# A change to a kernel

A Trainium2 kernel in Tile for eight cores. Each change is traced through the code before it is run; then its result is given, and at the end why.

## The inputs

From the reference program:

~~~python
D_MODEL = 2048
BATCH = 1
SEQ = 256
DEPTH = 1
CHUNK = 64
N_META = 16
CONV_WIDTH = D_MODEL // 2
CONV_GROUPS = 8
CONV_KERNEL = 31
HEAD_DIM = 128
N_DELTA_HEADS = (D_MODEL // 2) // HEAD_DIM
DELTA_WIDTH = N_DELTA_HEADS * HEAD_DIM
SHORT_CONV = 4
MIX_WIDTH = CONV_WIDTH + DELTA_WIDTH
N_GROUPS = 4
EXPERTS_PER_GROUP = 8
N_EXPERTS = N_GROUPS * EXPERTS_PER_GROUP
TOP_K = 2
D_EXPERT = 512
EPS = 1e-6
IN_COLS = 2 * CONV_WIDTH + 4 * DELTA_WIDTH + 2 * N_DELTA_HEADS
kernel_name = 'hybrid_conformer_deltanet_hmoe'
_drawn_inputs = setup_float32
def setup_float32(seed: int = 0) -> dict:
    key = jax.random.key(0)
    ks = jax.random.split(key, 24)
    f32 = jnp.float32
    def nrm(k, shape, scale):
        return jax.random.normal(k, shape, f32) * scale
    dt = jnp.exp(jax.random.uniform(ks[9], (DEPTH, N_DELTA_HEADS), f32, math.log(1e-3), math.log(1e-1)))
    return {
        'x': nrm(ks[0], (BATCH, SEQ, D_MODEL), 1.0),
        'meta': nrm(ks[1], (N_META, D_MODEL), 1.0),
        'attn_norm': 1.0 + nrm(ks[2], (DEPTH, D_MODEL), 0.02),
        'w_in': nrm(ks[3], (DEPTH, D_MODEL, IN_COLS), D_MODEL ** -0.5),
        'conv_dw_w': nrm(ks[4], (DEPTH, CONV_KERNEL, CONV_WIDTH), CONV_KERNEL ** -0.5),
        'conv_dw_b': nrm(ks[5], (DEPTH, CONV_WIDTH), 0.02),
        'conv_ln_g': 1.0 + nrm(ks[6], (DEPTH, CONV_WIDTH), 0.02),
        'conv_ln_b': nrm(ks[7], (DEPTH, CONV_WIDTH), 0.02),
        'short_conv_w': nrm(ks[8], (DEPTH, SHORT_CONV, 3 * DELTA_WIDTH), SHORT_CONV ** -0.5),
        'a_log': jnp.log(jax.random.uniform(ks[10], (DEPTH, N_DELTA_HEADS), f32, 1.0, 16.0)),
        'dt_bias': dt + jnp.log(-jnp.expm1(-dt)),
        'delta_norm_g': 1.0 + nrm(ks[11], (DEPTH, HEAD_DIM), 0.02),
        'w_out': nrm(ks[12], (DEPTH, MIX_WIDTH, D_MODEL), MIX_WIDTH ** -0.5),
        'ffn_norm': 1.0 + nrm(ks[13], (DEPTH, D_MODEL), 0.02),
        'w_group': nrm(ks[14], (DEPTH, D_MODEL, N_GROUPS), D_MODEL ** -0.5),
        'b_group': nrm(ks[15], (DEPTH, N_GROUPS), 0.01),
        'w_router': nrm(ks[16], (DEPTH, D_MODEL, N_EXPERTS), D_MODEL ** -0.5),
        'b_router': nrm(ks[17], (DEPTH, N_EXPERTS), 0.01),
        'w_gate': nrm(ks[18], (DEPTH, N_EXPERTS, D_MODEL, D_EXPERT), D_MODEL ** -0.5),
        'w_up': nrm(ks[19], (DEPTH, N_EXPERTS, D_MODEL, D_EXPERT), D_MODEL ** -0.5),
        'w_down': nrm(ks[20], (DEPTH, N_EXPERTS, D_EXPERT, D_MODEL), D_EXPERT ** -0.5),
        'final_norm': 1.0 + nrm(ks[21], (D_MODEL,), 0.02),
    }
def setup_float32(seed=0):
    import zlib
    import numpy as np
    out = dict(_drawn_inputs(seed))
    spreads = {}
    factors = {'attn_norm': 3.403,
     'conv_ln_g': 12.531,
     'conv_ln_b': 24.536,
     'delta_norm_g': 3.714,
     'ffn_norm': 2.875,
     'b_group': 177.141,
     'b_router': 5.294,
     'final_norm': 21.144,
     'conv_dw_b': 3.368}
    for name, (base, spread) in spreads.items():
        noise = np.random.default_rng([zlib.crc32(name.encode()), seed]).standard_normal(out[name].shape)
        drawn = base * np.exp(spread * noise) if base else spread * noise
        out[name] = jnp.asarray(drawn.astype(out[name].dtype))
    for name, factor in factors.items():
        out[name] = (out[name] * factor).astype(out[name].dtype)
    return out
def setup_inputs():
    return {k: jnp.asarray(v).astype(jnp.bfloat16) for k, v in setup_float32(0).items()}
~~~

## The kernel

This version passes the check below. Parts that the changes do not touch are left out, as marked.

~~~python
import numpy as np
import ml_dtypes
from concourse import mybir
import concourse.bass as bass
F32 = mybir.dt.float32
F16 = mybir.dt.float16
BF16 = mybir.dt.bfloat16
I32 = mybir.dt.int32
U32 = mybir.dt.uint32
ACT = mybir.ActivationFunctionType
ALU = mybir.AluOpType
AX = mybir.AxisListType
ALL8 = [list(range(8))]
S8 = ("core_a", "core_b", "hbm")
EPS = 1e-6
C = 128
NSL = 4 * C
NOSYNC = mybir.DependencyInfo(mybir.DependencyClass.NoSync, mybir.DependencyReason.DATA)
SYNC = mybir.DependencyInfo(mybir.DependencyClass.Sync, mybir.DependencyReason.DATA)
def input_shard_spec():
    return {
        "w_gate": (None, S8, None, None),
# ... lines 23 to 34 left out
def kernel(tc, ins, outs):
# ... lines 36 to 39 left out
    pid_act = nc.scalar.partition_id()
    pid_dve = nc.vector.partition_id()
    def bc(ap, shape):
        return ap.broadcast_to(shape)
    ptab = nc.inline_tensor((4.0 * np.arange(8)).astype(np.float32).reshape(8, 1), name="pidtab")
    cst = tc.alloc_tile_pool(name="cst", bufs=1)
    wpool = tc.alloc_tile_pool(name="wpool", bufs=7)
    late = tc.alloc_tile_pool(name="late", bufs=1)
    ptp = tc.alloc_tile_pool(name="ptp", bufs=2, space=bass.MemoryType.PSUM)
    pmm = tc.alloc_tile_pool(name="pmm", bufs=4, space=bass.MemoryType.PSUM)
    pbk = tc.alloc_tile_pool(name="pbk", bufs=2, space=bass.MemoryType.PSUM)
    mx = tc.alloc_tile_pool(name="mx", bufs=1)
    def ps(shape, dt=F32, name="mm"):
        return pmm.tile(shape, dt, tag="mm", name=name)
    def pst_(shape, dt=F32, name="tp"):
        return ptp.tile(shape, dt, tag="tp", name=name)
    def slot16(name):
        return wpool.tile([128, 8192], BF16, tag="ws", name=name)
# ... lines 58 to 63 left out
    junkm = sC[0:16, 6144:8192]
    uh = sD[:, 0:4352].bitcast(F16).rearrange("p (j t) -> p j t", j=16)
    dsc = sD[:, 4352:5888].rearrange("p (k c) -> p k c", k=12)
    ul = sE[:, 0:4352].bitcast(F16).rearrange("p (j t) -> p j t", j=16)
# ... lines 68 to 70 left out
    R_AN, R_SC = 0, 16
    R_FN, R_CW, R_CB, R_LG, R_LB, R_NG, R_FS = 28, 44, 75, 76, 77, 78, 79
    NV = 81
    vecA = mx.tile([28, 128], BF16, name="vecA")
    vecB = mx.tile([53, 128], BF16, name="vecB")
    sy.dma_start(out=xm, in_=ins["meta"][:, :])
    s.dma_start(out=vecA[0:16, :], in_=ins["attn_norm"][0].rearrange("(j p) -> j p", p=128))
    for q in range(3):
        s.dma_start(out=vecA[16 + 4 * q:20 + 4 * q, :],
                    in_=ins["short_conv_w"][0, :, bass.ds(pid_act * 128 + 1024 * q, 128)])
    sy.dma_start(out=xt[:, 0, :], in_=ins["x"][0, 0:128, :])
    sy.dma_start(out=xt[:, 1, :], in_=ins["x"][0, 128:256, :])
    wbd = mx.tile([128, 16, 16], BF16, name="wbd")
    with nc.allow_non_contiguous_dma(reason="gate columns"):
        sy.dma_start(out=wbd[:], in_=ins["w_in"][0, :, 6144:6160].rearrange("(j p) c -> p j c", p=128))
    adt = cst.tile([128, 2], BF16, name="adt")
    GA, GB, Q, K, V, Z = range(6)
    def load_seg(sg):
        sy.dma_start(out=win[sg],
                     in_=ins["w_in"][0, :, bass.ds(pid_sp * 128 + 1024 * sg, 128)].rearrange("(j p) c -> p j c", p=128))
    load_seg(K)
    sy.dma_start(out=adt[:, 0:1], in_=ins["a_log"][0].partition_broadcast(128))
    sy.dma_start(out=adt[:, 1:2], in_=ins["dt_bias"][0].partition_broadcast(128))
    sy.dma_start(out=vecB[16:47, :], in_=ins["conv_dw_w"][0])
    sy.dma_start(out=vecB[47:48, :], in_=ins["conv_dw_b"][:, :])
    sy.dma_start(out=vecB[48:49, :], in_=ins["conv_ln_g"][:, :])
    sy.dma_start(out=vecB[49:50, :], in_=ins["conv_ln_b"][:, :])
    sy.dma_start(out=vecB[50:51, :], in_=ins["delta_norm_g"][:, :])
    sy.dma_start(out=vecB[0:16, :], in_=ins["ffn_norm"][0].rearrange("(j p) -> j p", p=128))
    sy.dma_start(out=vecB[51:53, :],
                 in_=ins["ffn_norm"][0, bass.ds(pid_sp * 256, 256)].rearrange("(j p) -> j p", p=128))
    for sg in [GB, GA, V, Q, Z]:
        load_seg(sg)
    pid4 = cst.tile([128, 1], F32, name="pid4")
    sy.dma_start(out=pid4[:], in_=ptab[bass.ds(pid_sp, 1), 0].partition_broadcast(128))
    wo = late.tile([128, 16, 256], BF16, tag="b8a", name="wo")
    wor = ins["w_out"][0].rearrange("(k p) d -> p k d", p=128)
    sy.dma_start(out=wo[:, 8:16, :], in_=wor[:, 8:16, :])
    sy.dma_start(out=wo[:, 0:8, :], in_=wor[:, 0:8, :])
    xres = late.tile([128, 2, 256], BF16, name="xres")
    sy.dma_start(out=xres[:], in_=ins["x"][0, :, bass.ds(pid_sp * 256, 256)].rearrange("(b p) d -> p b d", p=128))
    wrb = late.tile([128, 2, 36], BF16, name="wrb")
    sy.dma_start(out=wrb[:, :, 0:4], in_=ins["w_group"][0].rearrange("(j p) c -> p j c", p=128))
    sy.dma_start(out=wrb[:, :, 4:36], in_=ins["w_router"][0].rearrange("(j p) c -> p j c", p=128))
    biasb = late.tile([128, 36], BF16, name="biasb")
# ... lines 116 to 118 left out
    def wload(out_, in_):
        d = sy.dma_start(out=out_, in_=in_)
        if len(chain) >= 3:
            tc.add_manual_dep(d.ins, chain[-3], SYNC, reason="bounded prefetch")
        chain.append(d.ins.name)
    def load_gu(name, e):
        w = slot16(f"{name}{e}")[:].rearrange("p (j f) -> p j f", j=16)
        for h in range(4):
            wload(w[:, 4 * h:4 * h + 4, :], ins[name][0, e, 512 * h:512 * h + 512, :].rearrange("(j p) f -> p j f", p=128))
        return w
    def load_dn(n):
        w = slot16(f"wd{n}")[:].rearrange("p (e j f) -> p e j f", e=4, j=4)
        for e in range(4):
            wload(w[:, e], ins["w_down"][0, e, :, 512 * n:512 * n + 512].rearrange("(j p) f -> p j f", p=128))
        return w
    WG, WU = [None] * 4, [None] * 4
# ... lines 135 to 137 left out
    def inorder(r):
        if last_pe[0] is not None:
            tc.add_manual_dep(r.ins, last_pe[0], NOSYNC, reason="PE order")
        last_pe[0] = r.ins.name
        return r
    def mm(out_, lhsT, rhs, start=True, stop=True):
        return inorder(pe.matmul(out_, lhsT=lhsT, rhs=rhs, start=start, stop=stop))
    def tr(out_, in_, ident):
        return inorder(pe.transpose(out_, in_, ident))
    def psb(shape, dt=F32, name="bk"):
        return pbk.tile(shape, dt, tag="bk", name=name)
    onef = cst.tile([128, 128], F32, name="onef")
    g.memset(onef[:], 1.0)
    idf = cst.tile([128, 128], F32, name="idf")
    idb = cst.tile([128, 128], BF16, name="idb")
    id16 = cst.tile([128, 128], F16, name="id16")
    for t_ in (idb, idf, id16):
        g.affine_select(out=t_[:], in_=onef[:], pattern=[[-1, 128]], compare_op=ALU.is_equal, fill=0.0, base=0, channel_multiplier=1)
    upf = cst.tile([128, 128], F32, name="upf")
    g.affine_select(out=upf[:], in_=onef[:], pattern=[[1, 128]], compare_op=ALU.is_ge, fill=0.0, base=0, channel_multiplier=-1)
    zf = mx.tile([128, 128], F32, tag="zt", bufs=1, name="zf")
    g.memset(zf[:], 0.0)
    neg = mx.tile([128, 128], F32, name="neg")
    g.affine_select(out=neg[:], in_=zf[:], pattern=[[1, 128]], compare_op=ALU.is_ge, fill=-1e30, base=0, channel_multiplier=-1)
    pos = mx.tile([128, 128], F32, name="pos")
    g.affine_select(out=pos[:], in_=zf[:], pattern=[[-1, 128]], compare_op=ALU.is_ge, fill=1e30, base=-1, channel_multiplier=1)
    bd = {b: mx.tile([128, 128], F16, name=f"bd{b}") for b in (16, 32, 64)}
    sel_tmp = mx.tile([128, 128], F32, tag="zt", bufs=1, name="sel_tmp")
# ... lines 166 to 171 left out
    bdsu = mx.tile([128, 128], F32, name="bdsu")
# ... lines 173 to 175 left out
    DM = {}
    for b, hi, lo in ((32, bd[32], bd[16]), (64, bd[64], bd[32])):
        DM[b] = mx.tile([128, 128], F16, name=f"dm{b}")
        g.tensor_tensor(out=DM[b][:], in0=lo[:], in1=hi[:], op=ALU.subtract)
    DM[128] = mx.tile([128, 128], F16, name="dm128")
    g.tensor_scalar(out=DM[128][:], in0=bd[64][:], scalar1=-1.0, scalar2=None, op0=ALU.add)
    nbd16 = mx.tile([128, 128], F16, name="nbd16")
    g.tensor_scalar(out=nbd16[:], in0=bd[16][:], scalar1=-1.0, scalar2=None, op0=ALU.mult)
    onem = cst.tile([128, 128], F32, name="onem")
    v.memset(onem[:], 1.0 / 128.0)
    oneb = cst.tile([128, 128], BF16, name="oneb")
    v.memset(oneb[:], 1.0)
    mhalf = cst.tile([128, 272], F32, name="mhalf")
    v.memset(mhalf[:], -0.5)
    def rsq(dst, src, scale, eps, shape, nm):
        x = cst.tile(shape, F32, name=nm + "x")
        v.tensor_scalar(out=x[:], in0=src, scalar1=scale, scalar2=eps, op0=ALU.mult, op1=ALU.add)
        g.tensor_tensor(out=dst, in0=x[:], in1=mhalf[:, 0:shape[1]], op=ALU.pow)
    def rsq_wide(dst, p, eps):
        v.tensor_scalar(out=dst, in0=p, scalar1=eps, scalar2=None, op0=ALU.add)
        g.tensor_tensor(out=dst, in0=dst, in1=mhalf[:, 0:dst.shape[1]], op=ALU.pow)
    s.preload_act_table_set("exp_and_others")
    ss = mx.tile([128, 3], F32, name="ss")
    v.memset(ss[:, 0:1], 0.0)
    s.activation(out=junkm, in_=xm, func=ACT.Square, accum_out=ss[0:16, 0:1])
    for b in range(2):
        v.tensor_tensor_reduce(out=junk[:, b, :], in0=xt[:, b, :], in1=xt[:, b, :], scale=1.0, scalar=0.0,
                               op0=ALU.mult, op1=ALU.add, accum_out=ss[:, 1 + b:2 + b])
    vc = cst.tile([128, NV], F32, name="vc")
    pvA = psb([128, 28], BF16, name="pvA")
    tr(pvA[:], vecA[:], idb[0:28, 0:28])
    s.activation(out=vc[:, 0:28], in_=pvA[:], func=ACT.Copy)
    for k in (4, 5, 6, 7, 0, 1, 2, 3, 8, 9, 10, 11):
        g.tensor_scalar(out=dsc[:, k, :], in0=idb[:], scalar1=vc[:, R_SC + k:R_SC + k + 1], scalar2=None, op0=ALU.mult)
    pts = []
    for q in range(6):
        nj = 3 if q < 5 else 1
        pt = (ps if q < 4 else pst_)([128, 3, 272], BF16, name=f"pt{q}")
        for jj in range(nj):
            j = 3 * q + jj
            for b in range(2):
                tr(pt[:, jj, 16 + 128 * b:144 + 128 * b], xt[:, b, 128 * j:128 * j + 128], idb[:])
            tr(pt[:, jj, 0:16], xm[:, 128 * j:128 * j + 128], idb[0:16, 0:16])
            s.activation(out=uh[:, j, :], in_=pt[:, jj, :], func=ACT.Copy, scale=vc[:, j:j + 1])
            pts.append(pt[:, jj, :])
    rc = mx.tile([128, 3], F32, name="rc")
    rsq(rc[:], ss[:], 1.0 / 2048, EPS, [128, 3], "r1")
    dr = mx.tile([128, 272], F32, tag="w1", bufs=1, name="dr")
    v.tensor_scalar(out=dr[:, 0:16], in0=idf[:, 0:16], scalar1=rc[:, 0:1], scalar2=None, op0=ALU.mult)
    for b in range(2):
        v.tensor_scalar(out=dr[:, 16 + 128 * b:144 + 128 * b], in0=idf[:], scalar1=rc[:, b + 1:b + 2], scalar2=None, op0=ALU.mult)
    OFF = [0, 16, 144]
    pbd = psb([128, 3, 16], name="pbd")
    for b in range(3):
        for j in range(16):
            mm(pbd[:, b, :], uh[:, j, OFF[b]:OFF[b] + 128], wbd[:, j, :], start=(j == 0), stop=(j == 15))
    def inproj(sg, two, p):
        for j in range(16):
            yield lambda j=j: mm(p[:], win[sg][:, j, :], uh[:, j, :], start=(j == 0), stop=(j == 15 and not two))
        if two:
            for j in range(16):
                yield lambda j=j: mm(p[:], win[sg][:, j, :], ul[:, j, :], start=False, stop=(j == 15))
    def run(it):
        for f in it:
            f()
    pK = psb([128, 272], name="pinK")
    run(inproj(K, False, pK))
    prb = pst_([128, 272], name="prb")
    mm(prb[:], onef[:], dr[:])
    rB = xE[:, 0:272]
    s.activation(out=rB[:], in_=prb[:], func=ACT.Copy)
    bg = mx.tile([128, 3, 16], F32, name="bg")
    v.tensor_tensor(out=bg[:], in0=pbd[:], in1=bc(rc[:].unsqueeze(2), [128, 3, 16]), op=ALU.mult)
    adf = mx.tile([128, 2], F32, name="adf")
    v.tensor_copy(adf[:], adt[:])
    bdt = mx.tile([128, 2, 3], F32, name="bdt")
    v.tensor_copy(bdt[:, 1, :], bg[:, :, bass.ds(pid_dve + 8, 1)].rearrange("p b c -> p (b c)"))
    v.tensor_copy(bdt[:, 0, :], bg[:, :, bass.ds(pid_dve, 1)].rearrange("p b c -> p (b c)"))
    m16 = mx.tile([128, 1], F32, name="m16")
    g.tensor_copy(m16[:], bd[16][:, 0:1])
    nega = mx.tile([128, 1], F32, name="nega")
    s.activation(out=nega[:], in_=adf[:, 0:1], func=ACT.Exp)
    t1 = mx.tile([128, 3], F32, name="t1")
    s.activation(out=t1[:], in_=bdt[:, 1, :], func=ACT.Abs, bias=adf[:, 1:2])
    t2 = mx.tile([128, 3], F32, name="t2")
    s.activation(out=t2[:], in_=t1[:], func=ACT.Exp, scale=-1.0)
    beta = mx.tile([128, 3], F32, name="beta")
    s.activation(out=beta[:], in_=bdt[:, 0, :], func=ACT.Tanh, scale=0.5)
    t3 = mx.tile([128, 3], F32, name="t3")
    s.activation(out=t3[:], in_=t2[:], func=ACT.Ln, bias=1.0)
    gl = mx.tile([128, 3], F32, name="gl")
    v.tensor_scalar(out=gl[:], in0=bdt[:, 1, :], scalar1=adf[:, 1:2], scalar2=0.0, op0=ALU.add, op1=ALU.max)
    v.tensor_tensor(out=gl[:], in0=gl[:], in1=t3[:], op=ALU.add)
    v.tensor_scalar(out=gl[:], in0=gl[:], scalar1=nega[:], scalar2=-1.0, op0=ALU.mult, op1=ALU.mult)
    v.tensor_scalar(out=gl[:, 0:1], in0=gl[:, 0:1], scalar1=m16[:], scalar2=None, op0=ALU.mult)
    v.tensor_scalar(out=beta[:], in0=beta[:], scalar1=0.5, scalar2=0.5, op0=ALU.mult, op1=ALU.add)
    v.tensor_scalar(out=beta[:, 0:1], in0=beta[:, 0:1], scalar1=m16[:], scalar2=None, op0=ALU.mult)
    def short_pp(p, qi):
        pp = mx.tile([128, 275], F16, name=f"pp{qi}")
        g.memset(pp[:, 0:3], 0.0)
        v.tensor_tensor(out=pp[:, 3:275], in0=p[:], in1=rB[:], op=ALU.mult)
        return pp
    def short_conv(c, pp, qi):
        for k in range(4):
            yield lambda k=k: mm(c[:], dsc[:, 4 * qi + k, :], pp[:, k:k + 272], start=(k == 0), stop=(k == 3))
    def short_silu(c, qi):
        th = mx.tile([128, 272], F32, tag="th", bufs=2, name=f"th{qi}")
        s.activation(out=th[:], in_=c[:], func=ACT.Tanh, scale=0.5)
        y = mx.tile([128, 272], F16, name=f"y{qi}")
        v.scalar_tensor_tensor(out=y[:], in0=th[:], scalar=1.0, in1=c[:], op0=ALU.add, op1=ALU.mult)
        return y
    NPE = 17
    T_PE = list(range(0, NPE))
    T_DV = list(range(NPE, 25))
    T_PO = list(range(25, 31))
    res = {}
    def ul_part(j0, j1):
        for j in range(j0, j1):
            v.scalar_tensor_tensor(out=ul[:, j, :], in0=pts[j], scalar=vc[:, j:j + 1], in1=uh[:, j, :], op0=ALU.mult, op1=ALU.subtract)
    def bulk_gen():
        pB = psb([128, 272], name="pinGB")
        yield from inproj(GB, True, pB)
        bB = mx.tile([128, 272], F32, name="bB")
        v.tensor_tensor(out=bB[:], in0=pB[:], in1=rB[:], op=ALU.mult)
        s.activation(out=bB[:], in_=bB[:], func=ACT.Tanh, scale=0.5)
        pA = psb([128, 272], name="pinGA")
        yield from inproj(GA, True, pA)
        aB = mx.tile([128, 272], F32, tag="w1", bufs=1, name="aB")
        v.tensor_tensor(out=aB[:], in0=pA[:], in1=rB[:], op=ALU.mult)
        y32 = xE[:, 272:558]
        g.memset(y32[:, 0:14], 0.0)
        v.scalar_tensor_tensor(out=y32[:, 14:286], in0=bB[:], scalar=1.0, in1=aB[:], op0=ALU.add, op1=ALU.mult)
        yhi = mx.tile([128, 286], BF16, name="yhi")
        ylo = mx.tile([128, 286], BF16, name="ylo")
        s.activation(out=yhi[:], in_=y32[:], func=ACT.Copy)
        g.tensor_tensor(out=ylo[:], in0=y32[:], in1=yhi[:], op=ALU.subtract)
        cb2 = mx.tile([128, 1], F32, name="cb2")
        v.tensor_scalar(out=cb2[:], in0=vc[:, R_CB:R_CB + 1], scalar1=2.0, scalar2=None, op0=ALU.mult)
        accD = mx.tile([128, 256], F32, name="accD")
        accP = mx.tile([128, 256], F32, name="accP")
        for i, k in enumerate(T_PO):
            w = vc[:, R_CW + k:R_CW + k + 1]
            if i == 0:
                g.tensor_scalar(out=accP[:], in0=y32[:, k:k + 256], scalar1=w, scalar2=None, op0=ALU.mult)
            else:
                tmpP = mx.tile([128, 256], F32, tag="tmpP", bufs=2, name=f"tmpP{k}")
                s.activation(out=tmpP[:], in_=y32[:, k:k + 256], func=ACT.Copy, scale=w)
                g.tensor_tensor(out=accP[:], in0=accP[:], in1=tmpP[:], op=ALU.add)
        res.update(y32=y32, accD=accD, accP=accP, cb2=cb2)
        pV = psb([128, 272], name="pinV")
# ... lines 326 to 340 left out
        zr = mx.tile([128, 256], F32, name="zr")
        v.tensor_tensor(out=zr[:], in0=pZ_[:, 16:272], in1=rB[:, 16:272], op=ALU.mult)
        tz = mx.tile([128, 256], F32, name="tz")
        s.activation(out=tz[:], in_=zr[:], func=ACT.Tanh, scale=0.5)
        dv_taps(6, len(T_DV))
        hng = mx.tile([128, 1], F32, name="hng")
        v.tensor_scalar(out=hng[:], in0=vc[:, R_NG:R_NG + 1], scalar1=0.5, scalar2=None, op0=ALU.mult)
        zg = mx.tile([128, 256], F32, name="zg")
        v.scalar_tensor_tensor(out=zg[:], in0=tz[:], scalar=1.0, in1=zr[:], op0=ALU.add, op1=ALU.mult)
        g.tensor_scalar(out=zg[:], in0=zg[:], scalar1=hng[:], scalar2=None, op0=ALU.mult)
        res["zg"] = zg
        pcv = psb([128, 256], name="pcv")
        n = 0
        for t in (yhi, ylo):
            for k in T_PE:
                yield lambda k=k, t=t, n=n: mm(pcv[:], dcw[k], t[:, k:k + 256], start=(n == 0), stop=(n == 2 * NPE - 1))
                n += 1
        res["pcv"] = pcv
    def dv_taps(a, b):
        for i in range(a, b):
            k = T_DV[i]
            w = vc[:, R_CW + k:R_CW + k + 1]
            if i == 0:
                v.tensor_scalar(out=res["accD"][:], in0=res["y32"][:, k:k + 256], scalar1=w, scalar2=res["cb2"][:], op0=ALU.mult, op1=ALU.add)
            else:
                v.scalar_tensor_tensor(out=res["accD"][:], in0=res["y32"][:, k:k + 256], scalar=w, in1=res["accD"][:], op0=ALU.mult, op1=ALU.add)
    bulk = bulk_gen()
    def fill(n):
        for _ in range(n):
            f = next(bulk, None)
            if f is None:
                return
            f()
# ... lines 374 to 379 left out
    sqk = mx.tile([128, 272], BF16, name="sqk")
    s.activation(out=sqk[:], in_=yk[:], func=ACT.Square, scale=0.5)
    ul_part(6, 12)
    fill(4)
    pgc = pst_([128, 3], name="pgc")
    mm(pgc[:], upf[:], gl[:])
    gc = mx.tile([128, 3], F32, name="gc")
    s.activation(out=gc[:], in_=pgc[:], func=ACT.Copy)
    pgb = ps([128, 3, 128], name="pgb")
    pbb = ps([128, 3, 128], name="pbb")
    for b in range(3):
        mm(pgb[:, b, :], bc(gl[:, b:b + 1], [128, 128]), upf[:])
    fill(2)
    pss = pst_([128, 272], name="pssk")
    mm(pss[:], oneb[:], sqk[:])
    rk = xE[:, 558:830]
    rsq_wide(rk[:], pss[:], EPS)
    kT = mx.tile([128, 272], F16, name="kT")
    v.scalar_tensor_tensor(out=kT[:], in0=yk[:], scalar=0.5, in1=rk[:], op0=ALU.mult, op1=ALU.mult)
    for b in range(3):
        mm(pbb[:, b, :], bc(beta[:, b:b + 1], [128, 128]), idf[:])
    df = mx.tile([128, 3, 128], F32, tag="ua", bufs=1, name="df")
    v.tensor_tensor(out=df[:], in0=pgb[:], in1=bc(gc[:].unsqueeze(2), [128, 3, 128]), op=ALU.subtract)
    decT = xD[:, 0:384].rearrange("p (b c) -> p b c", b=3)
    decS = mx.tile([128, 3, 128], F32, name="decS")
    v.tensor_tensor(out=decS[:], in0=df[:], in1=bc(pos[:].unsqueeze(1), [128, 3, 128]), op=ALU.max)
    v.tensor_tensor(out=decT[:], in0=df[:], in1=bc(neg[:].unsqueeze(1), [128, 3, 128]), op=ALU.min)
    s.activation(out=decS[:], in_=decS[:], func=ACT.Exp, scale=-1.0)
    s.activation(out=decT[:], in_=decT[:], func=ACT.Exp)
    DS = mx.tile([128, 3, 128], F32, tag="ua", bufs=1, name="DS")
    v.tensor_tensor(out=DS[:], in0=decS[:], in1=bc(beta[:].unsqueeze(2), [128, 3, 128]), op=ALU.mult)
    DS16 = xD[:, 768:1152].rearrange("p (b c) -> p b c", b=3)
    g.tensor_tensor(out=DS16[:], in0=DS[:], in1=bc(nbd16[:].unsqueeze(1), [128, 3, 128]), op=ALU.mult)
    dT16 = mx.tile([128, 3, 128], F32, tag="ub", bufs=1, name="dT16")
    v.tensor_tensor(out=dT16[:], in0=pbb[:], in1=bc(bdsu[:].unsqueeze(1), [128, 3, 128]), op=ALU.mult)
    v.tensor_tensor(out=dT16[:], in0=dT16[:], in1=decT[:], op=ALU.mult)
    egB = xD[:, 384:768].rearrange("p (b c) -> p b c", b=3)
    s.activation(out=egB[:], in_=pgb[:], func=ACT.Exp)
    egc = mx.tile([128, 3], F32, name="egc")
    s.activation(out=egc[:], in_=gc[:], func=ACT.Exp)
    kdc = mx.tile([128, 3], F32, name="kdc")
    s.activation(out=kdc[:], in_=df[:, :, 127], func=ACT.Exp)
    bgc = mx.tile([128, 3], F32, name="bgc")
    g.tensor_tensor(out=bgc[:], in0=beta[:], in1=egc[:], op=ALU.mult)
    hbeta = mx.tile([128, 3], F32, name="hbeta")
    g.tensor_scalar(out=hbeta[:], in0=beta[:], scalar1=0.5, scalar2=None, op0=ALU.mult)
    DSm = {}
    for b in (32, 64, 128):
        DSm[b] = mx.tile([128, 2, 128], F16, name=f"DSm{b}")
# ... lines 429 to 435 left out
    P = mx.tile([128, 3, 128], F16, tag="P", bufs=2, name="P0")
    v.tensor_tensor(out=P[:], in0=pG[:], in1=DS16[:], op=ALU.mult)
    Qm = mx.tile([128, 3, 128], F16, tag="Q", bufs=2, name="Q0")
    v.tensor_tensor(out=Qm[:], in0=pG[:], in1=dT16[:], op=ALU.mult)
    Gs = mx.tile([128, 2, 128], F16, name="Gs")
    s.activation(out=Gs[:], in_=pG[:, 1:3, :], func=ACT.Copy)
    E = {}
    for b in (32, 64, 128):
        E[b] = mx.tile([128, 2, 128], F16, name=f"E{b}")
        g.tensor_tensor(out=E[b][:], in0=Gs[:], in1=DSm[b][:], op=ALU.mult)
    pvB = pst_([128, 53], BF16, name="pvB")
    tr(pvB[:], vecB[:], idb[0:53, 0:53])
    s.activation(out=vc[:, 28:81], in_=pvB[:], func=ACT.Copy)
    dcw = [dcwA[:, k, :] for k in range(17)]
    for k in T_PE:
        if k % 2:
            s.activation(out=dcw[k], in_=idb[:], func=ACT.Copy, scale=vc[:, R_CW + k:R_CW + k + 1])
        else:
            g.tensor_scalar(out=dcw[k], in0=idb[:], scalar1=vc[:, R_CW + k:R_CW + k + 1], scalar2=None, op0=ALU.mult)
    pkt = pst_([128, 3, 128], F16, name="pkt")
    for b in range(3):
        tr(pkt[:, b, :], blk(kT, b), id16[:])
    kbg = mx.tile([128, 3, 128], F16, name="kbg")
    kd = mx.tile([128, 2, 128], F16, name="kd")
    for b in range(3):
        if b:
            s.activation(out=kbg[:, b, :], in_=pkt[:, b, :], func=ACT.Copy, scale=bgc[:, b:b + 1])
        if b < 2:
            s.activation(out=kd[:, b, :], in_=pkt[:, b, :], func=ACT.Copy, scale=kdc[:, b:b + 1])
    fill(7)
    idB = bc(id16[:].unsqueeze(1), [128, 3, 128])
    X = mx.tile([128, 3, 128], F16, tag="X", bufs=2, name="X1")
    g.tensor_tensor(out=X[:], in0=P[:], in1=idB, op=ALU.add)
    Zt = mx.tile([128, 3, 128], F16, tag="Z", bufs=2, name="Z1")
    v.tensor_tensor(out=Zt[:], in0=Qm[:], in1=idB, op=ALU.add)
    def mmn(p, lhs, rhs, n):
        for b in range(n):
            mm(p[:, b, :], lhs[:, b, :], rhs[:, b, :])
    def acc2(name, base, lhs, rhs, n):
        p = ps([128, n, 128], name=name)
        for b in range(n):
            mm(p[:, b, :], id16[:], base[:, b, :], start=True, stop=False)
            mm(p[:, b, :], lhs[:, b, :], rhs[:, b, :], start=False, stop=True)
        return p
    for st in range(3):
# ... lines 481 to 484 left out
        P2 = mx.tile([128, 3, 128], F16, tag="P", bufs=2, name=f"P{st + 1}")
        s.activation(out=P2[:], in_=pP[:], func=ACT.Copy)
        Q2 = mx.tile([128, 3, 128], F16, tag="Q", bufs=2, name=f"Q{st + 1}")
        v.tensor_copy(Q2[:], pQ[:])
        P, Qm = P2, Q2
# ... lines 490 to 492 left out
        X2 = mx.tile([128, 3, 128], F16, tag="X", bufs=2, name=f"X{st + 2}")
        v.tensor_copy(X2[:], pX[:])
        Z2 = mx.tile([128, 3, 128], F16, tag="Z", bufs=2, name=f"Z{st + 2}")
        s.activation(out=Z2[:], in_=pZ[:], func=ACT.Copy)
        X, Zt = X2, Z2
    fill(5)
    ZM = Zt
    X = X[:, 1:3, :]
    Zt = Zt[:, 1:3, :]
    for i, b in enumerate((32, 64, 128)):
        pp_ = ps([128, 2, 128], name=f"pp{b}")
        mmn(pp_, E[b], Zt, 2)
        Pp = mx.tile([128, 2, 128], F16, tag="Pp", bufs=2, name=f"Pp{b}")
# ... lines 506 to 508 left out
        Zn = mx.tile([128, 2, 128], F16, tag="Zn", bufs=2, name=f"Zn{b}")
        v.tensor_copy(Zn[:], pz[:])
        if b != 128:
            px = acc2(f"px{b}", X, Pp, X, 2)
            Xn = mx.tile([128, 2, 128], F16, tag="Xn", bufs=2, name=f"Xn{b}")
            s.activation(out=Xn[:], in_=px[:], func=ACT.Copy)
            X = Xn[:]
        Zt = Zn[:]
# ... lines 517 to 520 left out
    ZT = [ZM[:, 0, :], Zt[:, 0, :], Zt[:, 1, :]]
    pvt = pst_([128, 3, 128], F16, name="pvt")
    for b in range(3):
        tr(pvt[:, b, :], blk(yv, b), id16[:])
    vb = mx.tile([128, 3, 128], F16, name="vb")
    for b in range(3):
        s.activation(out=vb[:, b, :], in_=pvt[:, b, :], func=ACT.Copy, scale=hbeta[:, b:b + 1])
    pw = ps([128, 2, 128], name="pw")
    for b in (1, 2):
        mm(pw[:, b - 1, :], kbg[:, b, :], ZT[b])
    nwT = mx.tile([128, 2, 128], F16, name="nwT")
    v.tensor_scalar(out=nwT[:], in0=pw[:], scalar1=-1.0, scalar2=None, op0=ALU.mult)
    fill(3)
    vn = mx.tile([128, 3, 128], F16, name="vn")
    S = [None] * 2
    pu0 = ps([128, 128], name="pu0")
    mm(pu0[:], ZM[:, 0, :], vb[:, 0, :])
    s.activation(out=vn[:, 0, :], in_=pu0[:], func=ACT.Copy)
    pqk = pst_([128, 2, 128], name="pqk")
    for b in (1, 2):
        mm(pqk[:, b - 1, :], blk(kT, b), blk(yq, b))
    intraT = mx.tile([128, 2, 128], F16, name="intraT")
    v.tensor_tensor(out=intraT[:], in0=pqk[:], in1=decT[:, 1:3, :], op=ALU.mult)
    qdT = mx.tile([128, 2, 128], F16, name="qdT")
    g.tensor_tensor(out=qdT[:], in0=yq[:, 16:272].rearrange("p (b t) -> p b t", b=2), in1=egB[:, 1:3, :], op=ALU.mult)
    qsq = mx.tile([128, 256], BF16, name="qsq")
    s.activation(out=qsq[:], in_=yq[:, 16:272], func=ACT.Square, scale=float(np.sqrt(128.0 * EPS)))
    fill(3)
    pS0 = ps([128, 128], name="pS0")
    mm(pS0[:], kd[:, 0, :], vn[:, 0, :])
    S[0] = mx.tile([128, 128], F16, name="S0")
    s.activation(out=S[0][:], in_=pS0[:], func=ACT.Copy)
    fill(4)
    for b in (1, 2):
# ... lines 555 to 559 left out
        if b == 1:
            pst1 = ps([128, 128], name="pS1")
            mm(pst1[:], kd[:, 1, :], vn[:, 1, :])
            S[1] = mx.tile([128, 128], F16, name="S1")
            v.scalar_tensor_tensor(out=S[1][:], in0=S[0][:], scalar=egB[:, 1, 127:128], in1=pst1[:], op0=ALU.mult, op1=ALU.add)
            fill(5)
    po = ps([128, 2, 128], name="po")
# ... lines 567 to 571 left out
    mixd = late.tile([128, 256], F16, name="mixd")
    mixc = late.tile([128, 2, 256], BF16, name="mixc")
    ed = late.tile([128, 8, 256], F16, tag="b4", name="ed")
    ec = late.tile([128, 8, 2, 256], BF16, tag="b8b", name="ec")
    e2 = late.tile([128, 8, 2, 256], BF16, name="e2")
    el = late.tile([128, 8, 74], F32, name="el")
# ... lines 578 to 581 left out
    osq = mx.tile([128, 256], BF16, name="osq")
    s.activation(out=osq[:], in_=pof, func=ACT.Square, scale=float(128.0 ** -0.5))
    pms = ps([128, 256], name="pms")
    mm(pms[:], oneb[:], qsq[:], start=True, stop=False)
    mm(pms[:], oneb[:], osq[:], start=False, stop=True)
    of = mx.tile([128, 256], F32, name="of")
    v.tensor_tensor(out=of[:], in0=pof, in1=zg[:], op=ALU.mult)
    orr = mx.tile([128, 256], F32, name="orr")
    rsq_wide(orr[:], pms[:], 4 * EPS * EPS * 128.0)
    v.tensor_tensor(out=mixd[:], in0=of[:], in1=orr[:], op=ALU.mult)
    nd = cc.remote_dma_broadcast_einops(ed[:], mixd[:], remote_sem=sem_d, repeat="R p t -> S p R t")
    cv = mx.tile([128, 256], F32, tag="g1", bufs=4, name="cv")
    v.tensor_tensor(out=cv[:], in0=res["accD"][:], in1=pcv[:], op=ALU.add)
    v.tensor_tensor(out=cv[:], in0=cv[:], in1=res["accP"][:], op=ALU.add)
    pmu = ps([128, 256], name="pmu")
    mm(pmu[:], onem[:], cv[:])
    cvc = mx.tile([128, 256], F32, tag="g1", bufs=4, name="cvc")
    v.tensor_tensor(out=cvc[:], in0=cv[:], in1=pmu[:], op=ALU.subtract)
    cs = mx.tile([128, 256], F32, tag="g1", bufs=4, name="cs")
# ... lines 601 to 603 left out
    cr = mx.tile([128, 256], F32, tag="g1", bufs=4, name="cr")
    rsq_wide(cr[:], pvr[:], 4 * EPS)
    v.scalar_tensor_tensor(out=cvc[:], in0=cvc[:], scalar=vc[:, R_LG:R_LG + 1], in1=cr[:], op0=ALU.mult, op1=ALU.mult)
    hv = mx.tile([128, 256], F32, tag="g1", bufs=4, name="hv")
    v.tensor_scalar(out=hv[:], in0=cvc[:], scalar1=vc[:, R_LB:R_LB + 1], scalar2=0.5, op0=ALU.add, op1=ALU.mult)
    tv = mx.tile([128, 256], F32, tag="g1", bufs=4, name="tv")
    s.activation(out=tv[:], in_=hv[:], func=ACT.Tanh)
    m32 = mx.tile([128, 256], F32, tag="g1", bufs=4, name="m32")
    v.scalar_tensor_tensor(out=m32[:], in0=tv[:], scalar=1.0, in1=hv[:], op0=ALU.add, op1=ALU.mult)
    s.activation(out=mixc[:, 0, :], in_=m32[:], func=ACT.Copy)
    last_mix = v.tensor_tensor(out=mixc[:, 1, :], in0=m32[:], in1=mixc[:, 0, :], op=ALU.subtract)
    ncv = cc.remote_dma_broadcast_einops(ec[:], mixc[:], remote_sem=sem_c, repeat="R p c t -> S p R c t")
# ... lines 616 to 620 left out
    pmm = tc.alloc_tile_pool(name="pm2", bufs=6, space=bass.MemoryType.PSUM)
    mo = tc.alloc_tile_pool(name="mo", bufs=1)
# ... lines 623 to 629 left out
    h2 = late.tile([128, 2, 256], F32, name="h2")
    v.tensor_tensor(out=h2[:], in0=ph[:], in1=xres[:], op=ALU.add)
    wrf = late.tile([128, 2, 36], F32, name="wrf")
    for j in range(2):
        w_ = v.tensor_scalar(out=wrf[:, j, :], in0=wrb[:, j, :], scalar1=vc[:, R_FS + j:R_FS + j + 1], scalar2=None, op0=ALU.mult)
        tc.add_manual_dep(w_.ins, last_mix.ins.name, NOSYNC, reason="DVE order")
    ph2 = ps([128, 2, 2, 128], name="ph2")
    for b in range(2):
        for j in range(2):
            pe.transpose(ph2[:, b, j, :], h2[:, b, 128 * j:128 * j + 128], idf[:])
    h2T = mo.tile([128, 2, 2, 128], F32, tag="jt", name="h2T")
    v.tensor_copy(h2T[:, 0], ph2[:, 0])
    s.activation(out=h2T[:, 1], in_=ph2[:, 1], func=ACT.Copy)
    lgp = late.tile([128, 2, 37], F32, name="lgp")
    jk = mo.tile([128, 2, 256], F32, name="jk")
# ... lines 645 to 652 left out
    h2b = late.tile([128, 2, 256], BF16, name="h2b")
    s.activation(out=h2b[:], in_=h2[:], func=ACT.Copy)
    nh = cc.remote_dma_broadcast_einops(e2[:], h2b[:], remote_sem=sem_h, repeat="R p c t -> S p R c t")
    cc.wait_inc(sem_l, nl, acquire=[el[:]])
# ... lines 657 to 660 left out
    lg = mo.tile([128, 2, 37], F32, name="lg")
    v.tensor_reduce(out=lg[:].rearrange("p b c -> p (b c)"), in_=el[:].rearrange("p r c -> p c r"), axis=AX.X, op=ALU.add)
    r2 = mo.tile([128, 2], F32, name="r2")
    rsq(r2[:], lg[:, :, 36], 1.0 / 2048, EPS, [128, 2], "r2")
    lo = mo.tile([128, 2, 36], F32, name="lo")
    for b in range(2):
        v.scalar_tensor_tensor(out=lo[:, b, :], in0=lg[:, b, 0:36], scalar=r2[:, b:b + 1], in1=biasb[:], op0=ALU.mult, op1=ALU.add)
    gm = mo.tile([128, 2], F32, name="gm")
    v.tensor_reduce(out=gm[:], in_=lo[:, :, 0:4], axis=AX.X, op=ALU.max)
    gd = mo.tile([128, 2, 4], F32, name="gd")
    v.tensor_tensor(out=gd[:], in0=lo[:, :, 0:4], in1=bc(gm[:].unsqueeze(2), [128, 2, 4]), op=ALU.subtract)
    ge = mo.tile([128, 2, 4], F32, name="ge")
    s.activation(out=ge[:], in_=gd[:], func=ACT.Exp)
    pen = mo.tile([128, 2, 4], F32, name="pen")
    v.tensor_scalar(out=pen[:], in0=gd[:], scalar1=0.0, scalar2=-1e30, op0=ALU.is_lt, op1=ALU.mult)
    le = mo.tile([128, 2, 4, 8], F32, name="le")
    v.tensor_tensor(out=le[:], in0=lo[:, :, 4:36].rearrange("p b (g e) -> p b g e", g=4), in1=bc(pen[:].unsqueeze(3), [128, 2, 4, 8]), op=ALU.add)
    top = mo.tile([128, 2, 8], F32, name="top")
    idx = mo.tile([128, 2, 8], U32, name="idx")
    for b in range(2):
        v.max(out=top[:, b, :], in_=le[:, b].rearrange("p g e -> p (g e)"))
        v.max_index(out=idx[:, b, :], in_max=top[:, b, :], in_values=le[:, b].rearrange("p g e -> p (g e)"))
    idl = mo.tile([128, 2, 2], F32, name="idl")
    v.tensor_scalar(out=idl[:], in0=idx[:, :, 0:2], scalar1=pid4[:], scalar2=None, op0=ALU.subtract)
    iot4 = mo.tile([128, 4], F32, name="iot4")
    g.iota(iot4[:], pattern=[[1, 4]], base=0, channel_multiplier=0, allow_small_or_imprecise_dtypes=True)
    iotC = mo.tile([128, C], F32, name="iotC")
    g.iota(iotC[:], pattern=[[1, C]], base=1, channel_multiplier=0, allow_small_or_imprecise_dtypes=True)
    oh = mo.tile([128, 2, 2, 4], F32, name="oh")
    for b in range(2):
        v.tensor_tensor(out=oh[:, b], in0=bc(iot4[:].unsqueeze(1), [128, 2, 4]), in1=bc(idl[:, b].unsqueeze(2), [128, 2, 4]), op=ALU.is_equal)
    mk = mo.tile([128, 2, 4], F32, name="mk")
    v.tensor_tensor(out=mk[:], in0=oh[:, :, 0, :], in1=oh[:, :, 1, :], op=ALU.add)
    mkb = mo.tile([128, 2, 4], BF16, name="mkb")
    v.tensor_copy(mkb[:], mk[:])
    upb = mo.tile([128, 128], BF16, name="upb")
# ... lines 697 to 701 left out
    pg = mo.tile([128, 2], F32, name="pg")
    v.tensor_reduce(out=pg[:], in_=ge[:], axis=AX.X, op=ALU.add)
    v.reciprocal(pg[:], pg[:])
    w12 = mo.tile([128, 2, 2], F32, name="w12")
    dv = mo.tile([128, 2], F32, name="dv")
    v.tensor_tensor(out=dv[:], in0=top[:, :, 1], in1=top[:, :, 0], op=ALU.subtract)
    ev = mo.tile([128, 2], F32, name="ev")
    s.activation(out=ev[:], in_=dv[:], func=ACT.Exp)
    slot = mo.tile([128, 2, 4], F32, name="slot")
    v.tensor_tensor(out=slot[:], in0=pr[:], in1=mk[:], op=ALU.mult)
    sel = mo.tile([128, 2, 4, C], F16, name="sel")
    selw = mo.tile([128, 2, 4, C], F16, name="selw")
    for b in range(2):
        v.tensor_tensor(out=selw[:, b], in0=bc(iotC[:].unsqueeze(1), [128, 4, C]), in1=bc(slot[:, b].unsqueeze(2), [128, 4, C]), op=ALU.is_equal)
        v.tensor_scalar(out=sel[:, b], in0=selw[:, b], scalar1=r2[:, b:b + 1], scalar2=None, op0=ALU.mult)
    v.tensor_scalar(out=dv[:], in0=ev[:], scalar1=1.0, scalar2=None, op0=ALU.add)
    v.reciprocal(dv[:], dv[:])
    v.tensor_tensor(out=w12[:, :, 0], in0=dv[:], in1=pg[:], op=ALU.mult)
    v.tensor_tensor(out=w12[:, :, 1], in0=w12[:, :, 0], in1=ev[:], op=ALU.mult)
    ow = mo.tile([128, 2, 2, 4], F32, name="ow")
    for b in range(2):
        v.tensor_tensor(out=ow[:, b], in0=oh[:, b], in1=bc(w12[:, b].unsqueeze(2), [128, 2, 4]), op=ALU.mult)
    wt = mo.tile([128, 2, 4], F32, name="wt")
    v.tensor_tensor(out=wt[:], in0=ow[:, :, 0, :], in1=ow[:, :, 1, :], op=ALU.add)
    ug = mo.tile([128, 16, NSL], F16, name="ug")
    for j in range(16):
        r, dc = j // 2, j % 2
        pgt = ps([128, NSL], name=f"pgt{j}")
        for b in range(2):
            pe.matmul(pgt[:], lhsT=e2[:, r, b, 128 * dc:128 * dc + 128], rhs=sel[:, b].rearrange("p e c -> p (e c)"), start=(b == 0), stop=(b == 1))
        gcol = vc[:, R_FN + j:R_FN + j + 1]
        if j % 2:
            s.activation(out=ug[:, j, :], in_=pgt[:], func=ACT.Copy, scale=gcol)
        else:
            v.tensor_scalar(out=ug[:, j, :], in0=pgt[:], scalar1=gcol, scalar2=None, op0=ALU.mult)
    selT = mo.tile([128, 4, 2, 128], F16, name="selT")
# ... lines 738 to 740 left out
    for e in range(4):
        pst = ptp.tile([128, 2, 128], F16, tag="tp", name=f"pst{e}")
        for b in range(2):
            pe.transpose(pst[:, b, :], selw[:, b, e, :], id16[:])
        s.activation(out=selT[:, e], in_=pst[:], func=ACT.Copy)
    id8 = mo.tile([128, 128], BF16, name="id8")
    g.tensor_scalar(out=id8[:], in0=idf[:], scalar1=0.125, scalar2=None, op0=ALU.mult)
    hid = mo.tile([128, 4, 4, C], F16, name="hid")
    rin = mo.tile([128, 4, 8, 2, 64], BF16, name="rin")
    fa = late.tile([128, 4, 8, 2, 64], BF16, tag="b8b", name="fa")
    col2 = tc.collective(replica_groups=ALL8, shared_outs=[rin[:], fa[:]], sems=8, stream="out")
    c2 = col2.__enter__()
    WD = []
    for e in range(4):
# ... lines 755 to 761 left out
        te = mo.tile([128, 4, C], F32, tag="te", bufs=2, name=f"te{e}")
        s.activation(out=te[:], in_=pgg[:], func=ACT.Tanh, scale=0.5)
        v.scalar_tensor_tensor(out=te[:], in0=te[:], scalar=1.0, in1=pgg[:], op0=ALU.add, op1=ALU.mult)
        pu_ = ps([128, 4, C], name=f"puu{e}")
# ... lines 766 to 775 left out
    gB = late.tile([128, 2048], BF16, tag="b4", name="gB")
    sy.dma_start(out=gB[:], in_=ins["final_norm"][:].partition_broadcast(128))
    fo = late.tile([128, 2, 4, 8, 64], BF16, tag="b8a", name="fo")
    fss = mo.tile([128, 2, 4], F32, name="fss")
    sent = {}
    def final_piece(n):
        c2.wait_inc(c2.sems[4 + n], sent[4 + n], acquire=[fa[:, n]])
        fv = fa[:, n].rearrange("p r b d -> p b r d")
        for b in range(2):
            s.activation(out=jf[:].rearrange("p (r d) -> p r d", r=8), in_=fv[:, b], func=ACT.Square, accum_out=fss[:, b, n:n + 1])
            v.tensor_tensor(out=fo[:, b, n], in0=fv[:, b], in1=gB[:, 512 * n:512 * n + 512].rearrange("p (r d) -> p r d", r=8), op=ALU.mult)
    jf = mo.tile([128, 512], F32, tag="jt", name="jf")
    def rs_piece(n):
        c2.wait_inc(c2.sems[n], sent[n], acquire=[rin[:, n]])
        prr = ps([128, 128], name=f"prr{n}")
        for r in range(8):
            pe.matmul(prr[:], lhsT=idb[:], rhs=rin[:, n, r].rearrange("p b d -> p (b d)"), start=(r == 0), stop=(r == 7))
        h3 = mo.tile([128, 2, 64], BF16, tag="h3", bufs=2, name=f"h3{n}")
        v.tensor_copy(h3[:].rearrange("p b d -> p (b d)"), prr[:])
        sent[4 + n] = c2.remote_dma_broadcast_einops(fa[:, n], h3[:], remote_sem=c2.sems[4 + n], repeat="R p b d -> S p R b d")
    for n in range(4):
        wd = WD[n]
        ys = []
        for e in range(4):
# ... lines 800 to 802 left out
            y = mo.tile([128, 512], F16, tag="y", bufs=5, name=f"y{e}{n}")
# ... lines 804 to 806 left out
        acc = mo.tile([128, 2, 512], BF16, tag="acc", bufs=2, name=f"acc{n}")
# ... lines 808 to 825 left out
    fsum = mo.tile([128, 2], F32, name="fsum")
    v.tensor_reduce(out=fsum[:], in_=fss[:], axis=AX.X, op=ALU.add)
    rf = mo.tile([128, 2], F32, name="rf")
# ... lines 829 to 841 left out
~~~

## The check

Each version is built for the chip and then run in the instruction-level simulator with its race detector on. The run must end, and the outputs must be finite and agree with the reference within bounds. A version can fail by a data race, a semaphore race, a deadlock, NaN or inf, wrong values, a read of memory that it has not written, or a refusal by the build. The simulator fills memory that was never written with NaN and refuses most reads of bytes that still belong to an earlier tile. Tile gives a tile its slot at its first write; tiles of one tag take their slots in the order in which the code first writes them, while other ready work may be reordered; a deadlock over slots is found when the kernel is built.

## Change 1, to the kernel above

~~~diff
--- before.py
+++ after.py
@@ -185,16 +185,19 @@
     v.memset(onem[:], 1.0 / 128.0)
     oneb = cst.tile([128, 128], BF16, name="oneb")
     v.memset(oneb[:], 1.0)
-    mhalf = cst.tile([128, 272], F32, name="mhalf")
+    epst = cst.tile([128, 3], F32, name="epst")
+    for k_, e_ in enumerate((EPS, 4 * EPS * EPS * 128.0, 4 * EPS)):
+        v.memset(epst[:, k_:k_ + 1], e_)
+    mhalf = cst.tile([128, 3], F32, name="mhalf")
     v.memset(mhalf[:], -0.5)
     def rsq(dst, src, scale, eps, shape, nm):
         x = cst.tile(shape, F32, name=nm + "x")
         v.tensor_scalar(out=x[:], in0=src, scalar1=scale, scalar2=eps, op0=ALU.mult, op1=ALU.add)
         g.tensor_tensor(out=dst, in0=x[:], in1=mhalf[:, 0:shape[1]], op=ALU.pow)
     def rsq_wide(dst, p, eps):
-        v.tensor_scalar(out=dst, in0=p, scalar1=eps, scalar2=None, op0=ALU.add)
-        g.tensor_tensor(out=dst, in0=dst, in1=mhalf[:, 0:dst.shape[1]], op=ALU.pow)
-    s.preload_act_table_set("exp_and_others")
+        k = [EPS, 4 * EPS * EPS * 128.0, 4 * EPS].index(eps)
+        s.activation(out=dst, in_=p, func=ACT.Abs_reciprocal_sqrt, bias=epst[:, k:k + 1])
+    s.preload_act_table_set("natural_log_exp_and_others")
     ss = mx.tile([128, 3], F32, name="ss")
     v.memset(ss[:, 0:1], 0.0)
     s.activation(out=junkm, in_=xm, func=ACT.Square, accum_out=ss[0:16, 0:1])
@@ -216,14 +219,18 @@
             for b in range(2):
                 tr(pt[:, jj, 16 + 128 * b:144 + 128 * b], xt[:, b, 128 * j:128 * j + 128], idb[:])
             tr(pt[:, jj, 0:16], xm[:, 128 * j:128 * j + 128], idb[0:16, 0:16])
-            s.activation(out=uh[:, j, :], in_=pt[:, jj, :], func=ACT.Copy, scale=vc[:, j:j + 1])
             pts.append(pt[:, jj, :])
+    for j in range(16):
+        if j < 11:
+            last_uh = s.activation(out=uh[:, j, :], in_=pts[j], func=ACT.Copy, scale=vc[:, j:j + 1])
+        else:
+            v.tensor_scalar(out=uh[:, j, :], in0=pts[j], scalar1=vc[:, j:j + 1], scalar2=None, op0=ALU.mult)
     rc = mx.tile([128, 3], F32, name="rc")
     rsq(rc[:], ss[:], 1.0 / 2048, EPS, [128, 3], "r1")
     dr = mx.tile([128, 272], F32, tag="w1", bufs=1, name="dr")
     v.tensor_scalar(out=dr[:, 0:16], in0=idf[:, 0:16], scalar1=rc[:, 0:1], scalar2=None, op0=ALU.mult)
     for b in range(2):
-        v.tensor_scalar(out=dr[:, 16 + 128 * b:144 + 128 * b], in0=idf[:], scalar1=rc[:, b + 1:b + 2], scalar2=None, op0=ALU.mult)
+        last_dr = v.tensor_scalar(out=dr[:, 16 + 128 * b:144 + 128 * b], in0=idf[:], scalar1=rc[:, b + 1:b + 2], scalar2=None, op0=ALU.mult)
     OFF = [0, 16, 144]
     pbd = psb([128, 3, 16], name="pbd")
     for b in range(3):
@@ -244,23 +251,26 @@
     mm(prb[:], onef[:], dr[:])
     rB = xE[:, 0:272]
     s.activation(out=rB[:], in_=prb[:], func=ACT.Copy)
+    pvB = pst_([128, 53], BF16, name="pvB")
+    tr(pvB[:], vecB[:], idb[0:53, 0:53])
+    s.activation(out=vc[:, 28:81], in_=pvB[:], func=ACT.Copy)
     bg = mx.tile([128, 3, 16], F32, name="bg")
     v.tensor_tensor(out=bg[:], in0=pbd[:], in1=bc(rc[:].unsqueeze(2), [128, 3, 16]), op=ALU.mult)
     adf = mx.tile([128, 2], F32, name="adf")
-    v.tensor_copy(adf[:], adt[:])
+    tc.add_manual_dep(v.tensor_copy(adf[:], adt[:]).ins, last_dr.ins.name, NOSYNC, reason="order")
     bdt = mx.tile([128, 2, 3], F32, name="bdt")
     v.tensor_copy(bdt[:, 1, :], bg[:, :, bass.ds(pid_dve + 8, 1)].rearrange("p b c -> p (b c)"))
     v.tensor_copy(bdt[:, 0, :], bg[:, :, bass.ds(pid_dve, 1)].rearrange("p b c -> p (b c)"))
     m16 = mx.tile([128, 1], F32, name="m16")
     g.tensor_copy(m16[:], bd[16][:, 0:1])
     nega = mx.tile([128, 1], F32, name="nega")
-    s.activation(out=nega[:], in_=adf[:, 0:1], func=ACT.Exp)
+    tc.add_manual_dep(s.activation(out=nega[:], in_=adf[:, 0:1], func=ACT.Exp).ins, last_uh.ins.name, NOSYNC, reason="order")
     t1 = mx.tile([128, 3], F32, name="t1")
     s.activation(out=t1[:], in_=bdt[:, 1, :], func=ACT.Abs, bias=adf[:, 1:2])
     t2 = mx.tile([128, 3], F32, name="t2")
     s.activation(out=t2[:], in_=t1[:], func=ACT.Exp, scale=-1.0)
     beta = mx.tile([128, 3], F32, name="beta")
-    s.activation(out=beta[:], in_=bdt[:, 0, :], func=ACT.Tanh, scale=0.5)
+    s.activation(out=beta[:], in_=bdt[:, 0, :], func=ACT.Exp, scale=-1.0)
     t3 = mx.tile([128, 3], F32, name="t3")
     s.activation(out=t3[:], in_=t2[:], func=ACT.Ln, bias=1.0)
     gl = mx.tile([128, 3], F32, name="gl")
@@ -268,7 +278,8 @@
     v.tensor_tensor(out=gl[:], in0=gl[:], in1=t3[:], op=ALU.add)
     v.tensor_scalar(out=gl[:], in0=gl[:], scalar1=nega[:], scalar2=-1.0, op0=ALU.mult, op1=ALU.mult)
     v.tensor_scalar(out=gl[:, 0:1], in0=gl[:, 0:1], scalar1=m16[:], scalar2=None, op0=ALU.mult)
-    v.tensor_scalar(out=beta[:], in0=beta[:], scalar1=0.5, scalar2=0.5, op0=ALU.mult, op1=ALU.add)
+    v.tensor_scalar(out=beta[:], in0=beta[:], scalar1=1.0, scalar2=None, op0=ALU.add)
+    v.reciprocal(beta[:], beta[:])
     v.tensor_scalar(out=beta[:, 0:1], in0=beta[:, 0:1], scalar1=m16[:], scalar2=None, op0=ALU.mult)
     def short_pp(p, qi):
         pp = mx.tile([128, 275], F16, name=f"pp{qi}")
@@ -443,15 +454,7 @@
     for b in (32, 64, 128):
         E[b] = mx.tile([128, 2, 128], F16, name=f"E{b}")
         g.tensor_tensor(out=E[b][:], in0=Gs[:], in1=DSm[b][:], op=ALU.mult)
-    pvB = pst_([128, 53], BF16, name="pvB")
-    tr(pvB[:], vecB[:], idb[0:53, 0:53])
-    s.activation(out=vc[:, 28:81], in_=pvB[:], func=ACT.Copy)
     dcw = [dcwA[:, k, :] for k in range(17)]
-    for k in T_PE:
-        if k % 2:
-            s.activation(out=dcw[k], in_=idb[:], func=ACT.Copy, scale=vc[:, R_CW + k:R_CW + k + 1])
-        else:
-            g.tensor_scalar(out=dcw[k], in0=idb[:], scalar1=vc[:, R_CW + k:R_CW + k + 1], scalar2=None, op0=ALU.mult)
     pkt = pst_([128, 3, 128], F16, name="pkt")
     for b in range(3):
         tr(pkt[:, b, :], blk(kT, b), id16[:])
@@ -463,9 +466,14 @@
         if b < 2:
             s.activation(out=kd[:, b, :], in_=pkt[:, b, :], func=ACT.Copy, scale=kdc[:, b:b + 1])
     fill(7)
+    for k in T_PE:
+        if k % 2:
+            s.activation(out=dcw[k], in_=idb[:], func=ACT.Copy, scale=vc[:, R_CW + k:R_CW + k + 1])
+        else:
+            g.tensor_scalar(out=dcw[k], in0=idb[:], scalar1=vc[:, R_CW + k:R_CW + k + 1], scalar2=None, op0=ALU.mult)
     idB = bc(id16[:].unsqueeze(1), [128, 3, 128])
     X = mx.tile([128, 3, 128], F16, tag="X", bufs=2, name="X1")
-    g.tensor_tensor(out=X[:], in0=P[:], in1=idB, op=ALU.add)
+    v.tensor_tensor(out=X[:], in0=P[:], in1=idB, op=ALU.add)
     Zt = mx.tile([128, 3, 128], F16, tag="Z", bufs=2, name="Z1")
     v.tensor_tensor(out=Zt[:], in0=Qm[:], in1=idB, op=ALU.add)
     def mmn(p, lhs, rhs, n):
~~~

### Trace

1. Hunks in order.
   - `mhalf` shrinks to [128, 3]; `epst` [128, 3] F32 is new in `cst`.
   - `rsq_wide` becomes one ScalarE `Abs_reciprocal_sqrt` with a bias from `epst`; the preloaded table set changes.
   - The `uh` writes leave the transpose loop; j 0 to 10 go to ScalarE and j 11 to 15 to VectorE.
   - `last_dr` and `last_uh` carry two NOSYNC edges.
   - `pvB` (tag "tp") moves up to just after `prb`; the `dcw` writes move below `fill(7)`.
   - `beta` changes from a Tanh form to `Exp`, plus one, reciprocal.
   - `X1` moves from GpSimd to VectorE.

2. Is the narrower `mhalf` read too far? The printed readers are in `rsq`, with `mhalf[:, 0:shape[1]]`: shape [128, 3] for "r1" and [128, 2] for "r2". Both fit in three columns. The old wide reader in `rsq_wide` is gone. The final norm is left out; its destination `rf` is [128, 2], so the same helper would fit.

3. Does `.index(eps)` find the value? The printed calls pass `EPS`, `4 * EPS * EPS * 128.0` and `4 * EPS`, the same expressions as in the list, so the floats are equal and k is 0, 1, 2. The loop writes columns 0, 1 and 2 of `epst` by memset before any reader. A [128, 1] fp32 bias is a legal scalar pointer, and ScalarE may read the PSUM inputs `pss`, `pms` and `pvr`. The argument is a sum of squares plus a positive constant, the least being 5.12e-10, whose reciprocal root is about 4.4e4: finite. The Trainium skill (ScalarE: Activation LUTs) says that a pass of the compiler back end places a load before every activation needing one, so the preload name alone does not make Tanh wrong.

4. Does delaying the `uh` writes lock up PSUM? Tiles pt0 to pt3 take the four "mm" slots, and pt4 and pt5 the two "tp" slots, so all six fit at once. No slot has to return before the last transpose. Each tile is 3 × 272 × 2 = 1632 bytes, inside one bank. First trip j = 0 is on ScalarE, middle trip j = 10 on ScalarE and j = 11 on VectorE, both in pt3, last trip j = 15 on VectorE in pt5. Two engines thus read one bank; Tile orders any same-bank pair of two engines within a tensor. A VectorE read of bf16 PSUM with an F16 SBUF output is legal.

5. Does the earlier `pvB` make a cycle over "tp"? The tag's order is pt4, pt5, `prb`, `pvB`. `prb` takes the first slot released, and `pvB` the second or that of `prb` once `rB` has been read from it, so both come after the last reads of pt4 (j 12 to 14) or of pt5 (j 15), in `ul_part`. Those calls are partly left out. A `ul_part` instruction reads `pts[j]`, `vc[:, j:j+1]` with j at most 15, and `uh`; it needs neither `rB` nor `pvB`. The write `vc[:, 28:81]` touches columns disjoint from 0 to 15. VectorE work that is ready may be moved ahead, as `prb` needs too. On the printed lines no edge leads from `pvB` back into the `ul_part` reads.

6. Is `vecB` full when transposed? Rows 0:16, 16:47, 47, 48, 49, 50 and 51:53 all have DMAs issued earlier in the code, so the 53 rows are covered. `vc[:, 28:81]` is now written before its readers, earlier than previously.

7. Do the NOSYNC edges close a loop? `adf` follows `last_dr` on VectorE, and `last_dr` needs `rc`, hence `ss`. `nega` follows `last_uh` on ScalarE, which needs pt3 and `vc[:, 0:28]`. Neither predecessor reads `adf` or `nega`, so no loop forms.

8. Is a `dcw` column read before its write? The readers are the `pcv` closures, after GB (32 matmuls), GA (32) and more segments. Printed fills through the moved position are 4 + 2 + 7 = 13. Some fills may be left out, but 64 matmuls come before V alone. The printed lines show no early reader.

9. Is `X1` on VectorE sound? `P`, `id16` and `X` are F16 in SBUF, so the operands are legal.

10. What does `Exp` with scale -1 receive for `beta`? For real tokens the input is the normalised gate logit; with `attn_norm` near 3.4 its spread is a few units, so exp is finite. Block 0, however, has 128 rows and only 16 meta tokens. `v.memset(ss[:, 0:1], 0.0)` and `accum_out=ss[0:16, 0:1]` leave `ss[16:128, 0]` at 0. `rsq` then gives (0 + 1e-6)^-0.5 = 1000 in `rc[16:128, 0]`.

11. What multiplies that 1000? `pbd[:, 0, :]` uses `uh[:, j, 0:128]`, so rows 16 to 127 hold unnormalised tokens of `x`. Their dot product with a `w_in` column has spread about 3.4. `bg[16:128, 0, :]` is therefore about ±3400, and `bdt[:, 0, 0]` carries it. Any value below about -88 overflows fp32 in exp(-x); that is nearly half of the 112 rows, on every core and every schedule.

12. Is the infinity contained? `beta + 1` stays inf, `v.reciprocal` gives 0, and the `m16` multiply gives 0 times 0. Only after that do the matmul and `hbeta` read it, so no NaN follows arithmetically. The former Tanh saturated at ±1 and made no infinity. The neighbouring path uses `Abs` then Exp of a negative number, which falls to 0. So inf is written to `beta[:, 0]` by the activation itself, though the final outputs could remain finite.

13. Weighing: slots, aliases and constants show no fault on the printed lines. The one certain event is inf in the padded rows of `beta`, met early on every schedule. If infinities on the way are caught, the version would fail there; if only the outputs are examined, the reciprocal and mask would let it through. The forecast leans to the infinity.

Verdict before the run: it produces NaN or inf (chance of passing: 40 in 100).

### Result

The version produced NaN or inf.

~~~text
concourse.bass_interp.WorkerFailure: Worker process crashed during simulation: 1 (exit code 1), 2 (exit code 1), 3 (exit code 1), 4 (exit code 1), 5 (exit code 1), 6 (exit code 1), 7 (exit code 1), 8 (exit code 1)
Worker 1 raised bass_rust.NonfiniteError: dt.float32@bdt_404_set:[[6, 128], [1, 3]]_acted has 57 nonfinite elements, 14.84375%
(The other workers' errors are in this exception's `raised`, and on stderr.)
~~~

## Trying a fix

Steps 10 to 13 found this fault. Worker 1 names the activated read of `bdt`, [[6, 128], [1, 3]]: 57 of 384 values, 14.84375%, are nonfinite, about half of the 112 padded rows. The `Exp` argument needs a bound before the activation; a mask afterwards comes too late.

~~~diff
--- before.py
+++ after.py
@@ -262,4 +262,5 @@
     v.tensor_copy(bdt[:, 1, :], bg[:, :, bass.ds(pid_dve + 8, 1)].rearrange("p b c -> p (b c)"))
     v.tensor_copy(bdt[:, 0, :], bg[:, :, bass.ds(pid_dve, 1)].rearrange("p b c -> p (b c)"))
+    v.tensor_scalar(out=bdt[:, 0, :], in0=bdt[:, 0, :], scalar1=-60.0, scalar2=None, op0=ALU.max)
     m16 = mx.tile([128, 1], F32, name="m16")
     g.tensor_copy(m16[:], bd[16][:, 0:1])
~~~

With a floor of -60 the exponential is at most about 1.1e26, so the sum and its reciprocal stay finite, and `m16` still zeroes the padded rows. Real gate logits lie far above -60 and keep their values. No tile or slot is added. The remaining risk is a fault that the early crash hid, such as the accuracy of `Abs_reciprocal_sqrt` or the changed order around `pvB` and `dcw`; the odds still favour a pass. Chance of passing: 82 in 100.

The patched version passed the check.

The pass confirms that bounding the argument of `Exp` removes the infinity, and the check finds no second fault behind it. It is a cure: the written values change, and no check is loosened. It adds one small VectorE instruction and keeps every part of the change; the factor 1000 stays in the padded rows. The neighbouring `t2` needs no mending. The patched version was not run on a chip.

## Why change 1 failed

The rule that decides the case is the message's: the simulator rejects a nonfinite activation result at once, so the later reciprocal and `m16` mask do not count.

In the passing kernel the same padded rows met `ACT.Tanh`, which saturates.

On a chip only the checker objects: by the code inf plus 1 stays inf, its reciprocal is 0, and `m16` keeps those rows at 0 before any later use (not run).

The trace in hindsight. The forecast was right. Steps 10 and 11 decided it, and step 12's tracing to 0 holds by the code. The result settles step 13's doubt: an infinity on the way is caught at the activation. Steps 5 and 8 rested on left-out lines. The failing run stopped too early to test step 8's order; the patched version keeps both moves, of `pvB` and of the `dcw` writes, and passed.

To carry over. When a saturating function such as Tanh is replaced by an exponential form, work out the input's range in the padded rows too, including any scale produced by a zero-filled statistic, even if a later mask discards those rows.
